# A change to a kernel

A Trainium2 kernel in Tile. Each change is traced through the code before it is run; then its result is given, and at the end why.

## The inputs

From the reference program:

~~~python
D_MODEL = 2048
BATCH = 1
SEQ = 256
DEPTH = 1
DEC_BATCH = 8
DEC_SEQ = 1
PAST_LEN = 2048
PAGE_SIZE = 128
HEAD_DIM = 64
ATT_WIDTH = D_MODEL // 2
N_Q_HEADS = ATT_WIDTH // HEAD_DIM
N_KV_HEADS = 4
GQA_GROUP = N_Q_HEADS // N_KV_HEADS
KV_WIDTH = N_KV_HEADS * HEAD_DIM
RWKV_WIDTH = D_MODEL - ATT_WIDTH
RWKV_HEADS = RWKV_WIDTH // HEAD_DIM
WINDOW = 128
BLOCK = 128
N_BUCKETS = 32
MAX_DISTANCE = 128
DECAY_LORA = 64
AAA_LORA = 64
GATE_LORA = 128
D_FF = 5504
ATT_COLS = ATT_WIDTH + 2 * KV_WIDTH
SHIFT_COLS = 3 * RWKV_WIDTH + DECAY_LORA + AAA_LORA + GATE_LORA
IN_COLS = ATT_COLS + SHIFT_COLS
RMS_EPS = 1e-5
GN_EPS = 64e-5
FFN_RES = 0.5
kernel_name = "hymba_swa_sink_rwkv7_macaron_step"
~~~

The reference program's inputs, by name, type and shape:

~~~text
x_prompt: float32 [1, 256, 2048]
x_sample: float32 [8, 1, 2048]
cache_k: float32 [1, 8, 128, 4, 64]
cache_v: float32 [1, 8, 128, 4, 64]
state_wkv: float32 [1, 8, 16, 64, 64]
state_shift: float32 [1, 8, 3328]
rel_bias: float32 [32, 16]
ffn1_norm: float32 [1, 2048]
ffn1_w_gate: float32 [1, 2048, 5504]
ffn1_w_up: float32 [1, 2048, 5504]
ffn1_w_down: float32 [1, 5504, 2048]
mix_norm: float32 [1, 2048]
w_in: float32 [1, 2048, 4864]
attn_sinks: float32 [1, 16]
shift_mu: float32 [1, 3328]
decay_w0: float32 [1, 1024]
decay_w2: float32 [1, 64, 1024]
aaa_a0: float32 [1, 1024]
aaa_a2: float32 [1, 64, 1024]
gate_g2: float32 [1, 128, 1024]
key_k: float32 [1, 1024]
key_a: float32 [1, 1024]
bonus_r_k: float32 [1, 16, 64]
ln_x_w: float32 [1, 1024]
ln_x_b: float32 [1, 1024]
w_out: float32 [1, 2048, 2048]
ffn2_norm: float32 [1, 2048]
ffn2_w_gate: float32 [1, 2048, 5504]
ffn2_w_up: float32 [1, 2048, 5504]
ffn2_w_down: float32 [1, 5504, 2048]
final_norm: float32 [2048]
~~~

## The kernel

This version passes the check below. Parts that the changes do not touch are left out, as marked.

~~~python
import math
from contextlib import ExitStack, nullcontext
import numpy as np
import concourse.bass as bass
import concourse.tile as tile
from concourse import mybir
F32 = mybir.dt.float32
F32R = mybir.dt.float32r
AF = mybir.ActivationFunctionType
ALU = mybir.AluOpType
AX = mybir.AxisListType
P = 128
NP = 256
NB = 8
T = NP + NB
D = 2048
KD = 16
FF = 5504
NF = 43
NPAIR = 8
NSH = 26
NIN = 38
HALF = (slice(0, 64), slice(64, 128))
PARTS = [8, 7, 7, 7, 7, 7]
BATCH = [2, 2, 2, 2]
CH, NRAW, NHL = 4, 6, 4
NACC, NM = 3, 5
NH, NQ, NT, NLD = 16, 8, 16, 6
ROW = 320
NWARM = 11
NGM, NKR, NUV, NTT, NBT = 10, 5, 3, 2, 5
NSTEP = 4
DWAIT = (11, 11, 11, 3)
PW = (2, 1, 3, 2, 9)
LAG = (8, 7, 7, 7)
ALPHA = math.exp(-0.5)
LKV = 26
SHARE = 14
SEQ = [('b', 0), ('b', 1), ('b', 2), ('b', 3), ('kv', 0), ('kv', 1), ('kv', 2), ('kv', 3), ('q', 0), ('q', 1), ('q', 2), ('q', 3), ('q', 4), ('q', 5), ('q', 6), ('q', 7)]
PASS = [[0,1,2,3],[4,5,6,7],[8,9,10,11,12,13,14,15]]
VG1, VGM, VG2, VGF = 0, 16, 32, 48
VMU, VKK, VKA, VA0, VRK, VLW, VLB, VSK, VSD = 64, 90, 98, 106, 114, 122, 130, 138, 154
NVEC = 155
CID, CBO, CCM, CMK = 0, 128, 256, 384
def body(tc, I, O):
    nc = tc.nc
    V, A, G, TE, SP = nc.vector, nc.scalar, nc.gpsimd, nc.tensor, nc.sync
    cnt = [0]
    big = [None]
    def uid(s):
        cnt[0] += 1
        return f"{s}{cnt[0]}"
    def tt(e, out, a, b, op):
        return e.tensor_tensor(out=out, in0=a, in1=b, op=op)
    def stt(out, a, s, b, op0, op1):
        return V.scalar_tensor_tensor(out=out, in0=a, scalar=s, in1=b, op0=op0, op1=op1)
    def ts(e, out, a, s1, op0, s2=None, op1=None):
        k = {} if op1 is None else dict(op1=op1)
        e.tensor_scalar(out=out, in0=a, scalar1=s1, scalar2=s2, op0=op0, **k)
    def act(out, in_, f, **k):
        return A.activation(out=out, in_=in_, func=f, **k)
    def bc(ap, shape):
        return ap.broadcast_to(list(shape))
    def mm(out, lhsT, rhs, start=True, stop=True, **k):
        return TE.matmul(out, lhsT, rhs, start=start, stop=stop, **k)
    def behind(i):
        tc.add_manual_dep(i.ins, big[0].ins.name, mybir.DependencyInfo(mybir.DependencyClass.NoSync, mybir.DependencyReason.SCHED_ONLY))
        return i
    tasks = []
    def tick(hold=()):
        for g in list(tasks):
            if g not in hold and next(g, tasks) is tasks:
                tasks.remove(g)
    def drain(only, hold=()):
        while any(g in only for g in tasks):
            tick(hold)
    def spawn(g):
        tasks.append(g)
        return g
    def pause(n):
        for _ in range(n):
            yield
    with ExitStack() as ctx:
        cp = ctx.enter_context(tc.tile_pool(name="cp", bufs=1))
        sp = ctx.enter_context(tc.tile_pool(name="sp", bufs=1))
        wp = ctx.enter_context(tc.tile_pool(name="wp", bufs=1))
        pp = ctx.enter_context(tc.tile_pool(name="pp", bufs=1, space=bass.MemoryType.PSUM))
        dp = ctx.enter_context(tc.tile_pool(name="dp", bufs=1, space=bass.MemoryType.DRAM))
        cur = [None]
        def blk(tag, n, dt=F32):
            t = sp.tile([P, n * ROW + (16 if tag == "y" else 0)], dt, tag=tag, bufs=1, name=uid(tag))
            return [t[:, j * ROW:j * ROW + T] for j in range(n)]
        def pairs(*rows):
            return [(t[j], t[j - 1]) for t in rows for j in range(len(t) - 1, 0, -2)]
        def tmp(shape=(P, T), dt=F32):
            pool, n = cur[0]
            return pool.tile(list(shape), dt, tag="t", bufs=n, name=uid("t"))
        def acc():
            return pp.tile([P, 512], F32, tag="acc", bufs=NACC, name=uid("acc"))
        def mp():
            return pp.tile([P, 512], F32, tag="m", bufs=NM, name=uid("m"))
        def chunk(src, n, e, ahead=True):
            w = n * P
            with tc.high_priority() if ahead else nullcontext():
                raw = wp.tile([P, CH * P], F32, tag="raw", bufs=NRAW, name=uid("raw"))
                hi = wp.tile([P, CH * P], F32R, tag="hi", bufs=NHL, name=uid("hi"))
                lo = wp.tile([P, CH * P], F32R, tag="lo", bufs=NHL, name=uid("lo"))
                SP.dma_start(raw[:, :w], src)
                A.copy(hi[:, :w], raw[:, :w])
                tt(e, lo[:, :w], raw[:, :w], hi[:, :w].bitcast(F32), ALU.subtract)
            return hi, lo
        def gemm(ps, src, xs, step=None, rng=None, ahead=True, ready=None, share=False):
            n = len(xs)
            for k0 in range(0, n, CH):
                k1 = min(n, k0 + CH)
                if rng and k0 not in rng:
                    continue
                hi, lo = ready or chunk(src[:, k0 * P:k1 * P], k1 - k0, G if share and k0 // CH % 2 else V, ahead)
                for k in range(k0, k1):
                    xh, xl = xs[k]
                    c = slice((k - k0) * P, (k - k0 + 1) * P)
                    mm(ps[:, :T], hi[:, c], xh, k == 0, False)
                    mm(ps[:, :T], hi[:, c], xl, False, False)
                    big[0] = mm(ps[:, :T], lo[:, c], xh, False, k == n - 1)
                if step:
                    step()
        vec = cp.tile([P, NVEC], F32, name="vec")
        C = cp.tile([P, 512], F32, name="C")
        ss = cp.tile([P, NSH, NB], F32, name="ss")
        ones = cp.tile([P, P], F32, name="ones")
        G.memset(ones, 1.0)
        eps = cp.tile([P, 2], F32, name="eps")
        G.memset(eps[:, 0:1], 1e-5)
        G.memset(eps[:, 1:2], 64e-5)
        act(eps[:, 0:1], eps[:, 0:1], AF.Copy)
        warm = mp()
        for _ in range(NWARM):
            mm(warm[:, :P], ones, ones)
        def vc(i):
            return vec[:, i:i + 1]
        class Norm:
            def __init__(self, col, to=None, sq=None, most=2, gains=None):
                self.gains = vec[:, col:col + KD] if gains is None else gains
                self.most, self.xs, self.sums = most, [], [[], []]
                self.to, self.sq, self.free = to, sq, []
            def split(self, x, pin=False):
                k = len(self.xs)
                g = self.gains[:, k:k + 1]
                hi, lo = self.to[k]
                keep = tc.keep_in_program_order if pin else lambda i: i
                ins = keep(act(hi, x, AF.Copy, scale=g))
                keep(stt(lo, x, g, hi.bitcast(F32), ALU.mult, ALU.subtract))
                self.xs.append((hi, lo))
                return ins
            def square(self, x, e=0, pin=False):
                if not (self.sums[0] or self.sums[1] or self.free):
                    self.free = list(self.sq)
                sq = self.free.pop(0)
                keep = tc.keep_in_program_order if pin else lambda i: i
                if e:
                    keep(tt(V, sq, x, x, ALU.mult))
                else:
                    keep(act(sq, x, AF.Square))
                self.sums[e].append(sq)
                if len(self.sums[e]) == self.most:
                    a, b, *c = self.sums[e]
                    keep(tt((G, V)[e], b, b, a, ALU.add))
                    self.sums[e] = [b, *c]
                    self.free.append(a)
            def rstd(self, r):
                ps = mp()
                p = self.sums[0] + self.sums[1]
                for i, q in enumerate(p):
                    mm(ps[:, :T], ones, q, i == 0, i == len(p) - 1)
                act(r, ps[:, :T], AF.Sqrt, scale=1.0 / D, bias=eps[:, 0:1])
                V.reciprocal(r, r)
                return r
        def early(pi):
            keep = tc.keep_in_program_order
            if pi == 1:
                keep(A.dma_start(vec, I["vec"]))
                keep(A.dma_start(C, I["cst"]))
                keep(A.dma_start(ss, I["shs"]))
        copies = [(n, c, b) for n, c in (("ks", "ck"), ("vs", "cv")) for b in range(NB)]
        def copy_one():
            n, c, b = copies.pop()
            tc.keep_in_program_order(A.dma_start(O[n][b, 0:127, :], I[c][b, 1:128, :]))
        def hblock(nf):
            h = cur[0][0].tile([P, max(PARTS), 2, ROW], F32R, tag="h", bufs=2, name=uid("h"))
            return [(h[:, k, 1, :T], h[:, k, 0, :T]) for k in reversed(range(nf))]
        def ffn(nrm, xr, gu, dn, nxt, load, begin=None, side=None, ready=None):
            rstd = None
            f0 = 0
            for pi, nf in enumerate(PARTS):
# ... lines 195 to 219 left out
                for f in range(f0 + n0 if first else f0, f0 + nf):
                    pgu = [acc(), acc()]
                    if first and f == n0:
                        sq = iter(range(KD))
                        def step():
                            for k in [x for _, x in zip(range(2), sq)]:
                                nrm.square(xr[k], k % 2, True)
# ... lines 227 to 241 left out
                    for j, pg, pu in now:
                        E = V if last else G
# ... lines 244 to 262 left out
        def first_ffn(n2):
            def load(k0):
                return n1.split(xr[k0], True)
            def nxt(o):
                n2.split(xr[o])
                n2.square(xr[o])
                A.dma_start(xsp[o], xr[o])
            with tc.tile_pool(name="f1", bufs=1) as fp:
                cur[0] = (fp, NH)
                x0 = fp.tile([P, KD + T], F32, name="x0")
# ... lines 273 to 278 left out
                for e, j0, j1 in ((A, 1, 2), (SP, 2, 4)):
                    xg = fp.tile([P, j1 - j0, T], F32, name=uid("x"))
                    e.dma_start(xg, I["xT"][:, j0:j1, :])
                    xr += [xg[:, j] for j in range(j1 - j0)]
                def more(q):
                    xg = fp.tile([P, 4, T], F32, tag="x", bufs=3, name=uid("x"))
                    tc.keep_in_program_order(A.dma_start(xg, I["xT"][:, q * 4:q * 4 + 4, :]))
                    xr.extend(xg[:, j] for j in range(4))
                ffn(n1, xr, I["gu1"], I["dn1"], nxt, load, more, None, first)
        def dec_state(fp, XR):
# ... lines 289 to 291 left out
            def bj(i):
                return bc(XR[:, i:i + 1, :], shp)
            for k in range(64 // n):
                r = slice(k * n, k * n + n)
                S, t1, t2 = (fp.tile(list(shp), F32, tag="sd", bufs=9, name=uid("sd")) for _ in range(3))
# ... lines 297 to 299 left out
                keep(tt(V, S, S, bj(1), ALU.mult))
                keep(tt(V, t2, bc(XR[:, 0, r].unsqueeze(2), shp), bj(2), ALU.mult))
                keep(tt(V, S, S, t2, ALU.subtract))
                keep(tt(V, S, S, t1, ALU.add))
                yield
                SP.dma_start(O["wkvs"][:, r, :], S)
        def mixing(n2, n3, XD, XR):
            with tc.tile_pool(name="mx", bufs=1) as mx:
                cur[0] = (mx, NT)
                return mixing_body(mx, n2, n3, XD, XR)
        def mixing_body(mx, n2, n3, XD, XR):
            def fix(shape, name):
                return mx.tile(list(shape), F32, name=name)
            def ring(shape, tag, bufs):
                return mx.tile(list(shape), F32, tag=tag, bufs=bufs, name=uid(tag))
            def load(src, shape):
                t = ring(shape, "ld", NLD)
                SP.dma_start(t, src)
                return t
            ident, bo, cm = C[:, CID:CID + P], C[:, CBO:CBO + P], C[:, CCM:CCM + P]
            msk = C[:, CMK:CMK + P]
            keep = fix((P, NP), "keep")
            G.memset(keep, 1.0)
            G.memset(keep.rearrange("p (c t) -> p c t", c=4)[:, :, 0:1], 0.0)
            shc = fix((P, NSH, NB + 1), "shc")
            wc = fix((P, NPAIR, 4), "wc")
            tw = fix((65, T), "tw")
            G.memset(tw[64:65, :], 1.0)
            rs = fix((P, T), "rs")
            PJ = [fix((P, 268), f"pj{i}") for i in range(3)]
# ... lines 330 to 337 left out
            less = fix((P, 8), "less")
            ts(V, less, half[:, 0:8], -1.0, ALU.mult, 1.0, ALU.add)
            mu = vec[:, VMU:VMU + NSH]
            ts(V, nmu, mu, -1.0, ALU.mult, 1.0, ALU.add)
            tt(V, ss, ss, bc(mu.unsqueeze(2), (P, NSH, NB)), ALU.mult)
            qd = fix((P, 2, NB, 4), "qd")
            nbat = len(BATCH)
            scr = [dp.tile([BATCH[b] * 16, 1024], F32, tag=f"sa{b}", name=f"sa{b}") for b in range(nbat)]
            mixed = [None] * 16
            have = [False]
            def win(t):
                ps = acc()
                gemm(ps, I["win"][t], n2.xs, tick, share=t >= SHARE)
                if not have[0]:
                    n2.rstd(rs)
                    have[0] = True
                return ps
            def shifted(t, d):
                ps = win(t)
                pj = PJ[t % 3]
                with tc.high_priority():
                    tt(V, pj[:, 1:1 + T], ps[:, :T], rs, ALU.mult)
                G.tensor_copy(shc[:, t, :], pj[:, NP:NP + NB + 1])
                act(d[:, :NP], pj[:, 0:NP], AF.Copy, scale=vc(VMU + t))
                A.copy(d[:, NP:], ss[:, t, :])
                stt(d, pj[:, 1:1 + T], nmu[:, t:t + 1], d, ALU.mult, ALU.add)
                return d
            la, sgl = fix((P, T), "la"), fix((P, T), "sgl")
            class Batch:
                pass
            def c4(x):
                return x[:, :NP].rearrange("p (c t) -> p c t", c=4)
            def prep(p, bt, k, xrr, xk, xv):
                lw = load(I["lw"][p], (P, 256))
                zp = mp()
                mm(zp[:, :T], lw[0:65, 0:P], tw[0:65, :])
                ap = mp()
                mm(ap[:, :T], lw[:, P:2 * P], la)
                sg, a = tmp(), tmp()
                act(sg, zp[:, :T], AF.Tanh, scale=0.5)
                ts(G, sg, sg, 0.5, ALU.mult, 0.5, ALU.add)
                act(a, ap[:, :T], AF.Tanh, scale=0.5, bias=half[:, 8 + p:9 + p])
                kk, b = tmp(), tmp()
                act(kk, xk, AF.Copy, scale=vc(VKK + p))
                act(b, kk, AF.Square)
                yield from pause(PW[0])
                nps = mp()
                mm(nps[:, :T], bo, b)
                V.reciprocal(b, nps[:, :T])
                W, Wi = tmp((P, 4, 65)), tmp((P, 4, 64))
                V.tensor_tensor_scan(Wi.rearrange("p c t -> p (c t)"), keep, sg[:, :NP], 0.0, ALU.mult, ALU.add)
                G.memset(W[:, :, 0:1], 1.0)
                act(W[:, :, 1:65], Wi, AF.Exp, scale=-ALPHA)
                act(Wi, Wi, AF.Exp, scale=ALPHA)
                tc.keep_in_program_order(act(XD[:, 1, p, :], sg[:, NP:T], AF.Exp, scale=-ALPHA))
                G.tensor_copy(wc[:, p, :], W[:, :, 64])
                yield from pause(PW[1])
                rk = tmp((P, T + 2 * NB))
                stt(b, b, 1e24, kk, ALU.min, ALU.mult)
                stt(b, a, 1.0, b, ALU.add, ALU.mult)
                act(a, a, AF.Identity, scale=half[:, p:p + 1], bias=less[:, p:p + 1])
                kx = a
                tt(V, kx, a, xk, ALU.mult)
                stt(rk[:, :T], xrr, vc(VRK + p), kx, ALU.mult, ALU.mult)
                yield
                BK, KR = ring((P, 4, 3, 64), "bk", 2), ring((P, 3, 4, 64), "kr", NKR)
# ... lines 404 to 406 left out
                s4 = (P, 4, 2, 64)
                tt(V, BK[:, :, 0:3:2, :], bc(c4(b).unsqueeze(2), s4), bc(Wi.unsqueeze(2), s4), ALU.mult)
                tt(V, BK[:, :, 1, :], c4(kx), Wi, ALU.mult)
                ts(G, XD[:, 6, p, :], kk[:, NP:T], 0.5, ALU.mult)
                for i, src in ((2, b), (3, xv), (4, kx), (5, xrr)):
                    G.tensor_copy(XD[:, i, p, :], src[:, NP:T])
                dq = rk[:, T:].rearrange("p (s b) -> p s b", s=2)
                tt(G, XD[:, 7, p, :], XD[:, 1, p, :], XD[:, 5, p, :], ALU.mult)
                tt(G, dq, XD[:, 2:5:2, p, :], bc(XD[:, 5:6, p, :], (P, 2, NB)), ALU.mult)
                vp = mp()
                for tb in range(2):
# ... lines 418 to 461 left out
                BT = ring((P, 4, P), "BT", NBT)
# ... lines 463 to 483 left out
            def newbatch(i):
                bt = Batch()
                n = BATCH[i]
                bt.i, bt.n, bt.left, bt.p0, bt.near = i, n, n, sum(BATCH[:i]), 0
                bt.KR, bt.bv = [None] * n, [None] * n
                bt.Gm = [[None, None] for _ in range(n)]
                bt.BT = [None] * n
                bt.UV = ring((P, 4, n, P), "uv", NUV)
                return bt
            def chain(bt):
# ... lines 494 to 499 left out
                X = ring((ng * nr, 32, 32), "X", 1)
                Y = ring((ng * nr, nj, 32), "Xt", 1)
                SP.dma_start(X.rearrange("p s t -> p (s t)"), bc(scr[bt.i].unsqueeze(1), (nr, ng, 1024)))
                for g in range(ng):
                    SP.dma_start(Y.rearrange("(r g) j t -> g r j t", g=ng)[g],
                                 scr[bt.i].rearrange("r (j g t) -> g r j t", g=ng, t=32)[g])
                TT = ring((P, n * 4, 64), "TT", NTT)
                for h in range(2):
                    G.memset(TT[h * 64 + 32:h * 64 + 64, :, 0:32], 0.0)
                yield from pause(DWAIT[bt.i])
                for s in range(1, 31):
                    m, w = -(-s // ng), 31 - s
                    t = ring((ng * nr, m, w), "st", 2)
                    shp = (ng * nr, m, w)
                    keep = behind if s == 1 else lambda i: i
                    keep(tt(V, t, bc(X[:, s:s + 1, s + 1:], shp), bc(Y[:, :m, s:s + 1], shp), ALU.mult))
                    tt(V, Y[:, :m, s + 1:], Y[:, :m, s + 1:], t, ALU.add)
                    if s % NSTEP == 0:
                        yield
                YT = X[:, 0:nj, :]
                V.transpose(YT, Y)
                W, PT = ring((P, n, 3, 64), "W", 1), ring((P, n, 3, 64), "PT", 1)
                TN = PT.rearrange("p k c t -> p (k c t)")[:, :n * 128].rearrange("p (m t) -> p m t", t=32)
                tt(V, TN.rearrange("p m (j g) -> p m j g", g=ng), YT.rearrange("p j (m g) -> p m j g", g=ng),
                   bc(unit.rearrange("p (j g) -> p j g", g=ng).unsqueeze(1), (P, n * 4, nj, ng)), ALU.add)
                V.transpose(TT[:, :, 32:64], TN)
                for h in range(2):
                    x = h * 64
                    V.transpose(TT[x:x + 32, :, 0:32], TN[x:x + 32])
                yield from pause(LAG[bt.i])
                ps = mp()
                for k in range(n):
# ... lines 532 to 537 left out
                for h in range(2):
                    r = slice(h * 64 + 32, h * 64 + 64)
                    A.copy(zs[r], ps[r, :n * P].rearrange("p (c t) -> p c t", t=32))
                yield
                ps = mp()
                for j in range(4 * n):
                    for h in range(2):
                        r = slice(h * 64 + 32, h * 64 + 64)
                        mm(ps[h * 64:h * 64 + 32, j * 32:j * 32 + 32], zs[r, j, :], TT[r, j, 32:64])
                for h in range(2):
                    r = slice(h * 64, h * 64 + 32)
                    A.copy(TT[r, :, 32:64], ps[r, :n * P].rearrange("p (c t) -> p c t", t=32))
                yield from pause(2)
                Ys = [yb[bt.p0 + k] for k in range(n)]
                uv = bt.UV
                N = ring((P, n, 4, 64), "N", 1)
                ub, wb = mp(), mp()
                for k in range(n):
                    for c in range(4):
                        x = (k * 4 + c) * 64
                        for h in range(2):
                            r, o = HALF[h], HALF[1 - h]
                            mm(ub[o, x:x + 64], TT[r, k * 4 + c, :], bt.KR[k][r, 2, c, :])
                            if c:
                                mm(wb[r, x:x + 64], TT[r, k * 4 + c, :], bt.KR[k][r, 0, c, :])
                v = wb[:, :n * 256].rearrange("p (k c t) -> p k c t", k=n, c=4)
                A.copy(W, v[:, :, 1:4, :])
                v = ub[:, :n * 256].rearrange("p (k c t) -> p c k t", k=n, c=4)
                for h in range(2):
                    (V.tensor_copy, A.copy)[h](uv[HALF[h], :, :, HALF[h]], v[HALF[1 - h]])
                yield from pause(2)
                pb, gb = mp(), mp()
                for k in range(n):
                    for c in range(1, 4):
                        x = (k * 3 + c - 1) * 64
                        for h in range(2):
                            r, o = HALF[h], HALF[1 - h]
                            mm(pb[o, x:x + 64], W[r, k, c - 1, :], bt.BT[k][r, c, r])
                            mm(gb[r, x:x + 64], W[r, k, c - 1, :], bt.Gm[k][h][r, c, 64:128])
                v = pb[:, :n * 192].rearrange("p (k c t) -> p k c t", k=n, c=3)
                for h in range(2):
                    A.copy(PT[HALF[h]], v[HALF[1 - h]])
                v = gb[:, :n * 192].rearrange("p (k c t) -> p k c t", k=n, c=3)
                for k in range(n):
                    tt(V, bt.KR[k][:, 1, 1:4, :], v[:, k], bt.KR[k][:, 1, 1:4, :], ALU.add)
                pN, pY = mp(), mp()
                for k in range(n):
                    for c in range(4):
                        x = (k * 4 + c) * 64
                        for h in range(2):
                            r = HALF[h]
                            mm(pN[r, x:x + 64], bt.BT[k][:, c, r], uv[:, c, k, r])
                for k in range(n):
                    for c in range(4):
                        x = (k * 4 + c) * 64
                        for h in range(2):
                            mm(pY[HALF[1 - h], x:x + 64], uv[:, c, k, HALF[h]], bt.Gm[k][h][:, c, 64:128],
                               k + c == 0, c == 0, skip_group_check=True)
                tt(V, N, pN[:, :n * 256].rearrange("p (k c t) -> p k c t", k=n, c=4),
                   bc(wc[:, bt.p0:bt.p0 + n, :].unsqueeze(3), (P, n, 4, 64)), ALU.mult)
                yield
                S = N[:, :, 0, :]
                for c in range(1, 4):
                    ps = mp()
                    for k in range(n):
                        x = (k * 4 + c) * 64
                        for h in range(2):
                            r, o = HALF[h], HALF[1 - h]
                            mm(ps[r, k * 64:k * 64 + 64], PT[r, k, c - 1, :], S[r, k])
                            mm(pY[o, x:x + 64], S[r, k], bt.KR[k][r, 1, c, :], False, True, skip_group_check=True)
                    Z, Sn = ring((P, n, 64), "Z", 2), ring((P, n, 64), "S", 3)
                    for k in range(n):
                        stt(Z[:, k], S[:, k], wc[:, bt.p0 + k, c:c + 1], N[:, k, c, :], ALU.mult, ALU.add)
                    for k in range(n):
                        stt(Sn[:, k], ps[:, k * 64:k * 64 + 64], wc[:, bt.p0 + k, c:c + 1], Z[:, k], ALU.mult, ALU.add)
                    S = Sn
                    yield
                for k in range(n):
                    for h in range(2):
                        (A.copy, V.tensor_copy)[h](Ys[k][HALF[h], :NP], pY[HALF[1 - h], k * NP:(k + 1) * NP])
                    A.copy(Ys[k][:, NP:T], XD[:, 7, bt.p0 + k, :])
                for k in range(n):
                    A.dma_start(O["wkvp"][bt.p0 + k], S[:, k])
                g2s = [load(I["g2"][bt.p0 + k], (P, P)) for k in range(n)]
                gps = []
                gs = [gnorm(Ys[k]) for k in range(n)]
                for _ in range(PW[3] + 1):
                    for g in gs:
                        next(g)
                    yield
                for k in range(n):
                    p, o = bt.p0 + k, Ys[k]
                    gp = mp()
                    mm(gp[:, :T], g2s[k], sgl)
                    stt(o, o, vc(VLW + p), bt.bv[k], ALU.mult, ALU.add)
                    stt(o, o, vc(VLB + p), gp[:, :T], ALU.add, ALU.mult)
                    mixed[p] = o
                if len(bts) == nbat and bt is bts[-1]:
                    spawn(turned())
                yield
            def turned():
                yield from pause(3)
                ps, xt = mp(), mp()
                for i in range(5):
                    TE.transpose((ps, xt)[i > 3][0:64, i % 4 * P:i % 4 * P + P], XD[:, i, :, :], ident)
                yield
                for h in range(2):
                    A.copy(XR[HALF[h], 0:4], ps[0:64].rearrange("p (c t) -> p c t", c=4)[:, :, HALF[h]])
                    A.copy(XR[HALF[h], 4], xt[0:64, HALF[h]])
                yield
            def gnorm(y):
                yp = mp()
                mm(yp[:, :T], cm, y)
                r = tmp()
                act(r, yp[:, :T], AF.Square)
                yield from pause(PW[3])
                vp = mp()
                mm(vp[:, :T], bo, r)
                act(r, vp[:, :T], AF.Sqrt, scale=1.0 / 64, bias=eps[:, 1:2])
                V.reciprocal(r, r)
                tt(V, y, yp[:, :T], r, ALU.mult)
                yield
            kT, Vt = [None] * 2, [None] * 2
            dkv = fix((P, 2, 2, NB), "dkv")
            kvn = [None] * 2
            def kvtask(w, p, xs):
                for h in range(2):
                    r = HALF[h]
                    A.dma_start(O[("kp", "vp")[w]][p, r], xs[h % len(xs)][r, P:NP])
                    G.tensor_copy(dkv[r, w, p, :], xs[h % len(xs)][r, NP:T])
                yield
                x = xs[0]
                tp = mp()
                TE.transpose(tp[0:8, 256:384], dkv[:, w, p, :], ident)
                if w:
                    for tb in range(2):
                        TE.transpose(tp[:, tb * P:(tb + 1) * P], x[:, tb * P:(tb + 1) * P], ident)
                    Vt[p] = kvb[4 + p][:, :256].rearrange("p (c t) -> p c t", c=2)
                    A.copy(Vt[p], tp[:, :256].rearrange("p (c t) -> p c t", c=2))
                if p == 0:
                    kvn[w] = tmp((8, 256))
                A.copy(kvn[w][:, p * P:(p + 1) * P], tp[0:8, 256:384])
                if p:
                    A.dma_start(O[("ks", "vs")[w]][:, 127, :], kvn[w])
            def softmax(s, mxv, sinks, n):
                nm, sm, es = (ring((P, 4), "st" + x, 6) for x in "abc")
                ts(V, nm[:, :n], mxv[:, :n], -1.0, ALU.mult)
                for j in range(n):
                    act(s[j], s[j], AF.Exp, bias=nm[:, j:j + 1], accum_out=sm[:, j:j + 1])
                w = n // len(sinks)
                for h, x in enumerate(sinks):
                    act(es[:, h * w:(h + 1) * w], nm[:, h * w:(h + 1) * w], AF.Exp, bias=x)
                tt(V, sm[:, :n], sm[:, :n], es[:, :n], ALU.add)
                V.reciprocal(sm[:, :n], sm[:, :n])
                for j in range(n):
                    if j < 2:
                        ts(V, s[j], s[j], sm[:, j:j + 1], ALU.mult)
                    else:
                        act(s[j], s[j], AF.Copy, scale=sm[:, j:j + 1])
            def attend(t, q):
                p = t // 4
                G.tensor_copy(qd[:, p, :, t % 4], q[:, NP:T])
                bs = [load(I["bias"][(2 * p + h) * 4 + t % 4], (P, 256)) for h in range(2)]
                yield
                spp = [mp(), mp()]
                for h in range(2):
                    mm(spp[h][:, 0:256], q[:, P:NP], kT[p][h][:, 0:NP])
                    mm(spp[h][:, 256:384], q[:, 0:P], kT[p][h][:, 0:P])
                sc = [(tmp((P, 256)), tmp((P, P))) for h in range(2)]
                mxv = ring((P, 4), "mxv", 6)
                for h, sps in enumerate(spp):
                    s1, s0 = sc[h]
                    head = (2 * p + h) * 4 + t % 4
                    for s, a, b, j in ((s1, sps[:, 0:256], bs[h], 0), (s0, sps[:, 256:384], bs[h][:, P:256], 1)):
                        V.tensor_tensor_reduce(out=s, in0=a, in1=b, op0=ALU.add, op1=ALU.max, scale=1.0,
                                               scalar=vc(VSK + head), accum_out=mxv[:, 2 * h + j:2 * h + j + 1])
                softmax([x for y in sc for x in y], mxv, [vc(VSK + (2 * p + h) * 4 + t % 4) for h in range(2)], 4)
                yield
                yield from pause(PW[4])
                for s1, s0 in sc:
                    tp = mp()
                    TE.transpose(tp[:, 0:P], s0, ident)
                    TE.transpose(tp[:, P:2 * P], s1[:, 0:P], ident)
                    TE.transpose(tp[:, 2 * P:3 * P], s1[:, P:256], ident)
                    A.copy(s1, tp[:, 0:256])
                    V.tensor_copy(s0, tp[:, 256:384])
                yield
                pt = sc
                op = mp()
                for h in range(2):
                    mm(op[:, h * 256:h * 256 + 256], Vt[p][:, 0, :], pt[h][0], True, False)
                    mm(op[:, h * 256 + P:h * 256 + 256], Vt[p][:, 1, :], pt[h][1], False, True)
                for h in range(2):
                    A.copy(q[HALF[h], :NP], op[HALF[h], h * 256:h * 256 + 256])
                mixed[8 + t] = q
# ... lines 733 to 735 left out
            def dec_scores(p):
                yield
                qb = qbs[p]
                G.memset(qb, 0.0)
                for h in range(2):
                    r = HALF[h]
                    G.tensor_copy(qb[r, :, h, :], qd[r, p])
                yield
                sps = mp()
                sv = sps[:, :64].rearrange("p (h x) -> p h x", h=2)
                for b in range(0, NB, 2):
                    kc = load(I["kc"][p, b // 2], (P, 2, P))
                    for j in range(2):
                        mm(sv[:, :, (b + j) * 4:(b + j) * 4 + 4], kc[:, j, :], qb[:, b + j])
                    if b % 4 == 2:
                        yield
                A.copy(sd.rearrange("p (h x) -> p h x", h=2)[:, :, p * 32:p * 32 + 32], sv)
            def dec_attend(att, scores):
# ... lines 754 to 767 left out
                mxv = ring((P, 4), "mxv", 6)
                V.tensor_tensor_reduce(out=s, in0=s2[:, 0:129], in1=bd, op0=ALU.add, op1=ALU.max, scale=1.0,
                                       scalar=vc(VSD), accum_out=mxv[:, 0:1])
                softmax([s], mxv, [vc(VSD)], 1)
# ... lines 772 to 776 left out
                pt = sd
                A.copy(pt, tp[:, 0:P])
                pn = mp()
                mm(pn[:, 0:P], ones, dg)
                od = qbs[1].rearrange("p b h i -> p (b h i)").rearrange("p (a b i) -> p a b i", a=2, i=4)
                for p in range(2):
                    for h in range(2):
                        r = HALF[h]
                        x = h * 64 + p * 32
                        tt(V, od[r, p], pn[r, x:x + 32].rearrange("p (b i) -> p b i", i=4),
                           bc(dkv[r, 1, p, :].unsqueeze(2), (64, NB, 4)), ALU.mult)
                yield
                op = mp()
# ... lines 790 to 798 left out
                for h in range(2):
                    r = HALF[h]
                    tt(V, of[r], ov[r, h, :], of[r], ALU.add)
                odv[0] = od
            shifted(0, la)
            act(tw[0:64, :], la[0:64, :], AF.Tanh)
            shifted(1, sgl)
            act(sgl, sgl, AF.Tanh, scale=0.5)
            ts(G, sgl, sgl, 0.5, ALU.mult, 0.5, ALU.add)
            bat, att, bts, scores = [], [], [], []
            for kind, i in SEQ:
                if kind == "b":
                    bt = newbatch(i)
                    for k in range(BATCH[i]):
                        p = bt.p0 + k
                        x = [shifted(2 + 3 * p + j, tmp()) for j in range(3)]
                        spawn(prep(p, bt, k, *x))
                    bat.append(spawn(chain(bt)))
                    bts.append(bt)
                    if len(bat) == len(BATCH):
                        A.dma_start(O["sh"], shc)
                elif kind == "kv":
                    w, p = i // 2, i % 2
                    ps = win(LKV + i)
                    if w:
                        xs = (tmp(),)
                        with tc.high_priority():
                            tt(V, xs[0], ps[:, :T], rs, ALU.mult)
                    else:
                        xs = (kvb[2 * p], kvb[2 * p + 1])
                        kT[p] = xs
                        for h in range(2):
                            G.memset(xs[h][HALF[1 - h], :], 0.0)
                            with tc.high_priority():
                                tt(V, xs[h][HALF[h], :], ps[HALF[h], :T], rs[HALF[h], :], ALU.mult)
                    spawn(kvtask(w, p, xs))
                else:
                    ps = win(LKV + 4 + i)
                    q = ob[i]
                    with tc.high_priority():
                        stt(q, ps[:, :T], 0.125, rs, ALU.mult, ALU.mult)
                    att.append(spawn(attend(i, q)))
                    if i % 4 == 3:
                        scores.append(spawn(dec_scores(i // 4)))
                    if len(att) == 8:
                        att.append(spawn(dec_attend(list(att), scores)))
            n2.xs = None
            xr = blk("x1", 8) + blk("x0", 8)
            for o in range(KD):
                SP.dma_start(xr[o], xsp[o])
            def split(i, to):
                hi, lo = to
                n = T if i < 8 else NP
                A.copy(hi[:, :n], mixed[i][:, :n])
                tt((G, V)[i % 2], lo[:, :n], mixed[i][:, :n], hi[:, :n].bitcast(F32), ALU.subtract)
                mixed[i] = (hi, lo)
            def need(ks):
                return [g for i, g in enumerate(bat) if any(k // 2 == i for k in ks)] + (att[:8] if max(ks) > 7 else [])
            k0 = 0
            late = []
            n3.to = pairs(blk("y", 8, F32R))
            for pi, ks in enumerate(PASS):
                drain(need(ks))
                if ks[0] > 7:
                    late.append(blk("kv", 6, F32R))
                to = pairs(*(late + xs4[:2] if ks[0] > 7 else xs4[pi:pi + 1]))
                with tc.high_priority():
                    for k, t in zip(ks, to):
                        split(k, t)
                if ks[0] > 7:
                    drain(att)
                    with tc.high_priority():
                        for k in ks:
                            hi, lo = mixed[k]
                            src = odv[0][:, (k - 8) // 4, :, k % 4]
                            A.copy(hi[:, NP:], src)
                            tt((G, V)[k % 2], lo[:, NP:], src, hi[:, NP:].bitcast(F32), ALU.subtract)
                for o in range(KD):
                    ps = acc()
                    gemm(ps, I["wout"][o, :, k0 * P:(k0 + len(ks)) * P], [mixed[k] for k in ks], tick)
                    with tc.high_priority():
                        tt(V, xr[o], ps[:, :T], xr[o], ALU.add)
                    if pi == len(PASS) - 1 and o < CH:
                        n3.split(xr[o])
                for k in ks:
                    mixed[k] = None
                k0 += len(ks)
            drain(list(tasks))
            n3.to += pairs(blk("o", 8, F32R), *late, *xs4[:2])
            return xr
        def second_ffn(n3, xr, XR):
            fin = Norm(VGF, most=3)
            def load(k):
                if k >= CH:
                    n3.split(xr[k], True)
            with tc.tile_pool(name="f2", bufs=1) as fp:
                cur[0] = (fp, NH)
                ys = [fp.tile([P, 4, T], F32, tag="y", bufs=4, name=uid("y")) for _ in range(4)]
                rt = fp.tile([88, 48], F32, name="rt")
                sq = fp.tile([P, NQ, T], F32, name="sq")
                n3.sq = fin.sq = [sq[:, j] for j in range(NQ)]
                def nxt(o):
                    fin.square(xr[o])
                    if o == 0:
                        act(rt[:, 7:8], fin.sums[0][0][0:88, 0:1], AF.Sqrt)
                    act(ys[o // 4][:, o % 4], xr[o], AF.Copy, scale=vc(VGF + o))
                side = dec_state(fp, XR)
                ffn(n3, xr, I["gu2"], I["dn2"], nxt, load, None, side)
                assert next(side, side) is side
                p = fin.sums[0]
                sm, rp, hot = mp(), mp(), mp()
                for i, q in enumerate(p):
                    for j in range(3):
                        mm(sm[0:88, j:j + 1], q[:, j * 88:j * 88 + 88], ones[:, 0:1], i + j == 0, i == 1, skip_group_check=True)
                for _ in range(3):
                    mm(hot[:, :P], ones, p[1][:, :P])
                act(rt[:, 0:3], sm[0:88, 0:3], AF.Sqrt, scale=1.0 / D, bias=eps[0:88, 0:1])
                V.reciprocal(rt[:, 0:3], rt[:, 0:3])
                for j in range(3):
                    mm(rp[:, j * 88:j * 88 + 88], bc(rt[:, j:j + 1], (88, P)), C[0:88, CID:CID + 88])
                rb, again = tmp(), mp()
                for j in range(3):
                    mm(again[:, j * 88:j * 88 + 88], bc(rt[:, j:j + 1], (88, P)), C[0:88, CID:CID + 88])
                A.copy(rb, again[:, :T])
                for i, (e, o, n) in enumerate(((V, 0, 1), (V, 1, 1), (V, 2, 2), (V, 4, 4), (G, 8, 1), (V, 9, 2), (G, 11, 1), (V, 12, 3), (G, 15, 1))):
                    y = ys[o // 4][:, o % 4:o % 4 + n]
                    r = rb if e is G else rp[:, :T]
                    tt(e, y, y, bc(r.unsqueeze(1), (P, n, T)), ALU.mult)
                    (SP, A)[i % 2].dma_start(O["yT"][:, o:o + n, :], y)
        xsp = [dp.tile([P, T], F32, tag=f"xsp{o}", name=f"xsp{o}") for o in range(KD)]
        xs4 = [blk(f"x{i}", 8, F32R) for i in (3, 2, 1, 0)]
        kvb, ob, yb = blk("kv", 6), blk("o", 8), blk("y", 8)
        n2, n3 = Norm(VGM, pairs(*xs4), ob), Norm(VG2)
        first_ffn(n2)
        with tc.tile_pool(name="dx", bufs=1) as dx:
            XD = dx.tile([P, 8, NPAIR, NB], F32, name="XD")
            XR = dx.tile([P, 5, 64], F32, name="XR")
            second_ffn(n3, mixing(n2, n3, XD, XR), XR)
OUTS = dict(yT=(P, KD, T), kp=(2, P, P), vp=(2, P, P), ks=(NB, P, 256), vs=(NB, P, 256),
            wkvp=(NPAIR, P, 64), wkvs=(P, 64, 64), sh=(P, NSH, NB + 1))
def _sources():
    att, o = 1536, []
    t = lambda s: np.arange(s, s + P)
    o += [t(att + 3072), t(att + 3200)]
    for p in range(8):
        o += [t(att + j * 1024 + p * P) for j in range(3)]
    o += [t(1024), t(1152), t(1280), t(1408)]
    for q in range(8):
        o.append(_qcols(q))
    return np.concatenate(o)
def _qcols(t):
    p, i = t // 4, t % 4
    return np.concatenate([np.arange(h * 64, h * 64 + 64) for h in (8 * p + i, 8 * p + 4 + i)])
def _buckets():
    n = np.arange(0, 129)
    large = 16 + (np.log(np.maximum(n, 1) / 16.0) / math.log(8.0) * 16).astype(np.int64)
    return np.where(n < 16, n, np.minimum(large, 31))
# ... lines 956 to 1000 left out
def unlay(o):
    y = o["yT"].transpose(2, 1, 0).reshape(T, D)
    kv = lambda x: np.ascontiguousarray(x.reshape(2, 2, 64, P).transpose(3, 0, 1, 2)).reshape(1, 1, P, 4, 64)
    wp = o["wkvp"].reshape(16, 64, 64).transpose(0, 2, 1)[None, None]
    ws = o["wkvs"].reshape(2, 8, NB, 64, 64).transpose(2, 1, 0, 3, 4).reshape(1, NB, 16, 64, 64)
    sh = np.empty((9, NSH * P), np.float32)
    sh[:, _sources()[:NSH * P] - 1536] = o["sh"].transpose(2, 1, 0).reshape(9, NSH * P)
    c = np.ascontiguousarray
    return (c(y[None, :NP]), c(y[NP:, None]), kv(o["kp"]), kv(o["vp"]), c(wp), c(sh[None, None, 0]),
            c(o["ks"].reshape(1, NB, P, 4, 64)), c(o["vs"].reshape(1, NB, P, 4, 64)), c(ws), c(sh[None, 1:]))
def kernel(**inputs):
    import concourse.bacc as bacc
    from concourse.bass_utils import run_bass_kernel_spmd
    arrays = layout({k: np.asarray(v) for k, v in inputs.items()})
    nc = bacc.Bacc("TRN2", target_bir_lowering=False, num_devices=1, dynamic_dma_scratch_size=1024)
    I = {k: nc.dram_tensor("in_" + k, v.shape, mybir.dt.from_np(v.dtype), kind="ExternalInput").ap()
         for k, v in arrays.items()}
    O = {k: nc.dram_tensor("out_" + k, s, F32, kind="ExternalOutput").ap() for k, s in OUTS.items()}
    with tile.TileContext(nc, schedule_with_timeline_sim=True) as tc:
        body(tc, I, O)
    r = run_bass_kernel_spmd(nc, [{"in_" + k: v for k, v in arrays.items()}], core_ids=[0])
    return unlay({k: np.asarray(r.results[0]["out_" + k]) for k in OUTS})
~~~

## The check

Each version is built for the chip and then run in the instruction-level simulator with its race detector on. The run must end, and the outputs must be finite and agree with the reference within bounds. A version can fail by a data race, a semaphore race, a deadlock, NaN or inf, wrong values, a read of memory that it has not written, or a refusal by the build. The simulator fills memory that was never written with NaN and refuses most reads of bytes that still belong to an earlier tile. Tile gives a tile its slot at its first write; tiles of one tag take their slots in the order in which the code first writes them, while other ready work may be reordered; a deadlock over slots is found when the kernel is built.

## Change 1, to the kernel above

~~~diff
--- before.py
+++ after.py
@@ -29,15 +29,19 @@
 ROW = 320
 NWARM = 11
 NGM, NKR, NUV, NTT, NBT = 10, 5, 3, 2, 5
-NSTEP = 4
-DWAIT = (11, 11, 11, 3)
-PW = (2, 1, 3, 2, 9)
-LAG = (8, 7, 7, 7)
+LAG = (11, 7, 7, 7)
+P1 = 1
+P2 = 3
+TURN = 2
+SMALL = (1, 1, 1, 0)
+HOP = (2, 2)
+NSTEP = 5
+DWAIT = (11, 10, 11, 3)
+PW = (2, 1, 3, 3, 9)
 ALPHA = math.exp(-0.5)
 LKV = 26
-SHARE = 14
-SEQ = [('b', 0), ('b', 1), ('b', 2), ('b', 3), ('kv', 0), ('kv', 1), ('kv', 2), ('kv', 3), ('q', 0), ('q', 1), ('q', 2), ('q', 3), ('q', 4), ('q', 5), ('q', 6), ('q', 7)]
-PASS = [[0,1,2,3],[4,5,6,7],[8,9,10,11,12,13,14,15]]
+SEQ = [('b', 0), ('b', 1), ('b', 2), ('kv', 0), ('kv', 1), ('kv', 2), ('kv', 3), ('q', 0), ('q', 1), ('q', 2), ('q', 3), ('b', 3), ('q', 4), ('q', 5), ('q', 6), ('q', 7)]
+PASS = [[0, 1, 2, 3], [8, 9, 10, 11, 12, 13, 14, 15], [4, 5, 6, 7]]
 VG1, VGM, VG2, VGF = 0, 16, 32, 48
 VMU, VKK, VKA, VA0, VRK, VLW, VLB, VSK, VSD = 64, 90, 98, 106, 114, 122, 130, 138, 154
 NVEC = 155
@@ -109,13 +113,13 @@
                 A.copy(hi[:, :w], raw[:, :w])
                 tt(e, lo[:, :w], raw[:, :w], hi[:, :w].bitcast(F32), ALU.subtract)
             return hi, lo
-        def gemm(ps, src, xs, step=None, rng=None, ahead=True, ready=None, share=False):
+        def gemm(ps, src, xs, step=None, rng=None, ahead=True, ready=None):
             n = len(xs)
             for k0 in range(0, n, CH):
                 k1 = min(n, k0 + CH)
                 if rng and k0 not in rng:
                     continue
-                hi, lo = ready or chunk(src[:, k0 * P:k1 * P], k1 - k0, G if share and k0 // CH % 2 else V, ahead)
+                hi, lo = ready or chunk(src[:, k0 * P:k1 * P], k1 - k0, V, ahead)
                 for k in range(k0, k1):
                     xh, xl = xs[k]
                     c = slice((k - k0) * P, (k - k0 + 1) * P)
@@ -347,7 +351,7 @@
             have = [False]
             def win(t):
                 ps = acc()
-                gemm(ps, I["win"][t], n2.xs, tick, share=t >= SHARE)
+                gemm(ps, I["win"][t], n2.xs, tick)
                 if not have[0]:
                     n2.rstd(rs)
                     have[0] = True
@@ -365,6 +369,18 @@
             la, sgl = fix((P, T), "la"), fix((P, T), "sgl")
             class Batch:
                 pass
+            def sums(sq):
+                sm = mp()
+                for j in range(3):
+                    mm(sm[0:88, j * 2:j * 2 + 2], sq[:, j:T:3], bo[:, 0:P:64])
+                return sm[0:88, 0:6].rearrange("p (j h) -> p h j", h=2)
+            def spread(s, to):
+                d = dp.tile([2, T], F32, tag=uid("dr"), name=uid("dr"))
+                SP.dma_start(d.rearrange("h (p j) -> p h j", j=3), s)
+                yield from pause(HOP[0])
+                for h in range(2):
+                    behind(SP.dma_start(to[HALF[h]], bc(d[h:h + 1], (64, T))))
+                yield from pause(HOP[1])
             def c4(x):
                 return x[:, :NP].rearrange("p (c t) -> p c t", c=4)
             def prep(p, bt, k, xrr, xk, xv):
@@ -547,7 +563,7 @@
                 for h in range(2):
                     r = slice(h * 64, h * 64 + 32)
                     A.copy(TT[r, :, 32:64], ps[r, :n * P].rearrange("p (c t) -> p c t", t=32))
-                yield from pause(2)
+                yield from pause(P1)
                 Ys = [yb[bt.p0 + k] for k in range(n)]
                 uv = bt.UV
                 N = ring((P, n, 4, 64), "N", 1)
@@ -564,8 +580,8 @@
                 A.copy(W, v[:, :, 1:4, :])
                 v = ub[:, :n * 256].rearrange("p (k c t) -> p c k t", k=n, c=4)
                 for h in range(2):
-                    (V.tensor_copy, A.copy)[h](uv[HALF[h], :, :, HALF[h]], v[HALF[1 - h]])
-                yield from pause(2)
+                    (A.copy, V.tensor_copy)[h](uv[HALF[h], :, :, HALF[h]], v[HALF[1 - h]])
+                yield from pause(P2)
                 pb, gb = mp(), mp()
                 for k in range(n):
                     for c in range(1, 4):
@@ -620,8 +636,8 @@
                     A.dma_start(O["wkvp"][bt.p0 + k], S[:, k])
                 g2s = [load(I["g2"][bt.p0 + k], (P, P)) for k in range(n)]
                 gps = []
-                gs = [gnorm(Ys[k]) for k in range(n)]
-                for _ in range(PW[3] + 1):
+                gs = [gnorm(Ys[k], SMALL[bt.i]) for k in range(n)]
+                for _ in range(PW[3] + 1 + SMALL[bt.i] * sum(HOP)):
                     for g in gs:
                         next(g)
                     yield
@@ -636,7 +652,7 @@
                     spawn(turned())
                 yield
             def turned():
-                yield from pause(3)
+                yield from pause(TURN)
                 ps, xt = mp(), mp()
                 for i in range(5):
                     TE.transpose((ps, xt)[i > 3][0:64, i % 4 * P:i % 4 * P + P], XD[:, i, :, :], ident)
@@ -645,11 +661,21 @@
                     A.copy(XR[HALF[h], 0:4], ps[0:64].rearrange("p (c t) -> p c t", c=4)[:, :, HALF[h]])
                     A.copy(XR[HALF[h], 4], xt[0:64, HALF[h]])
                 yield
-            def gnorm(y):
+            def gnorm(y, small):
                 yp = mp()
                 mm(yp[:, :T], cm, y)
                 r = tmp()
                 act(r, yp[:, :T], AF.Square)
+                if small:
+                    A.copy(y, yp[:, :T])
+                    yield from pause(PW[3])
+                    s = ring((88, 2, 3), "s", 4)
+                    act(s, sums(r), AF.Sqrt, scale=1.0 / 64, bias=eps[0:88, 1:2])
+                    V.reciprocal(s, s)
+                    yield from spread(s, r)
+                    tt(V, y, y, r, ALU.mult)
+                    yield
+                    return
                 yield from pause(PW[3])
                 vp = mp()
                 mm(vp[:, :T], bo, r)
@@ -815,8 +841,6 @@
                         spawn(prep(p, bt, k, *x))
                     bat.append(spawn(chain(bt)))
                     bts.append(bt)
-                    if len(bat) == len(BATCH):
-                        A.dma_start(O["sh"], shc)
                 elif kind == "kv":
                     w, p = i // 2, i % 2
                     ps = win(LKV + i)
@@ -838,6 +862,8 @@
                     with tc.high_priority():
                         stt(q, ps[:, :T], 0.125, rs, ALU.mult, ALU.mult)
                     att.append(spawn(attend(i, q)))
+                    if i == 5:
+                        behind(A.dma_start(O["sh"], shc))
                     if i % 4 == 3:
                         scores.append(spawn(dec_scores(i // 4)))
                     if len(att) == 8:
@@ -856,12 +882,13 @@
                 return [g for i, g in enumerate(bat) if any(k // 2 == i for k in ks)] + (att[:8] if max(ks) > 7 else [])
             k0 = 0
             late = []
+            more = blk("e", 2, F32R)
             n3.to = pairs(blk("y", 8, F32R))
             for pi, ks in enumerate(PASS):
                 drain(need(ks))
                 if ks[0] > 7:
                     late.append(blk("kv", 6, F32R))
-                to = pairs(*(late + xs4[:2] if ks[0] > 7 else xs4[pi:pi + 1]))
+                to = pairs(*(late + [xs4[1], more] if ks[0] > 7 else xs4[:1]))
                 with tc.high_priority():
                     for k, t in zip(ks, to):
                         split(k, t)
@@ -884,7 +911,7 @@
                     mixed[k] = None
                 k0 += len(ks)
             drain(list(tasks))
-            n3.to += pairs(blk("o", 8, F32R), *late, *xs4[:2])
+            n3.to += pairs(blk("o", 8, F32R), *late, xs4[1], more)
             return xr
         def second_ffn(n3, xr, XR):
             fin = Norm(VGF, most=3)
~~~

### Trace

1. Hunks in order.
 - Constants: LAG, NSTEP, DWAIT and PW change; P1, P2, TURN, SMALL and HOP are new; SHARE goes. SEQ moves `('b', 3)` behind `('q', 3)`. PASS becomes 0-3, 8-15, 4-7.
 - `gemm`/`win`: the `share` argument goes, so every lo subtraction runs on V.
 - New `sums` (one `m` bank) and `spread` (a DRAM tile with a fresh tag, SP DMAs).
 - `chain`: pauses P1 and P2; the `uv` evacuation engines are swapped; the gnorm trip count changes.
 - `turned`: pause 2.
 - `gnorm`: a small path with ring `s` (88,2,3), 4 bufs.
 - The `O["sh"]` store moves to q index 5.
 - Tail: new block `e` (2 rows, F32R), a new choice of `to`, a new `n3.to`.

2. Shapes in `sums`. `sq[:, j:T:3]` has 264/3 = 88 columns, so the output has 88 partitions. `bo[:, 0:P:64]` is columns 0 and 64, giving (88, 2). Columns 2j and 2j+1 hold token 3p+j for each half. `rearrange("p (j h) -> p h j", h=2)` gives (88,2,3), equal to `s`. The old `mm(vp[:, :T], bo, r)` used all 128 columns of the same `bo`, and these two represent the halves. Does the second start flag destroy the first result? The Trainium skill's PSUM page says `first_mm` clears bits, not data, and each j is complete in its own columns. Closed.

3. `spread`. `d.rearrange("h (p j) -> p h j", j=3)` maps (p,j) to 3p+j, matching step 2. Each of two DMAs broadcasts row h over 64 partitions of `r`, so all 128x264 elements are written. Is `d` written before it is read? `d` is a tile of `dp`, written by the first DMA and read by the next two, so Tile holds the read for the write's completion; queue order alone would not suffice, as the skill's DMA page says. `r` was read by the three matmuls of `sums`, and the overwrite waits on them. `uid("dr")` is called once for the tag and once for the name, so no two calls share a tag.

4. Value of the small path. `A.copy(y, yp[:, :T])` stores the centred value after `mm(yp[:, :T], cm, y)` has read y; that WAR is on one tile. `act(s, sums(r), AF.Sqrt, scale=1.0 / 64, bias=eps[0:88, 1:2])` and the reciprocal compute what the wide path computed. `tt(V, y, y, r, ALU.mult)` has two SBUF inputs both starting at partition 0. No DMA touches PSUM.

5. Generator trips. Small path: pause 3, HOP 2+2, one yield: 8. Caller: `PW[3] + 1 + 1*4` = 8. Wide path (batch 3): 3+1 = 4, caller 4. The last `next` stops at the yield after the multiply, before `stt(o, o, ...)`, so no StopIteration and no missing step.

6. `behind` on DMAs. It adds a NoSync edge to the most recent gemm matmul, already emitted, so no cycle arises. Data waits are separate and remain. For `O["sh"]`: q index 5 follows `('b', 3)` in SEQ, so all 26 `shc` columns are written by code before the store.

7. Could slots with bufs=1 deadlock, as LAG[0] grew to 11? Take base 0 at chain 0's DMA step. DWAIT resumes at 11; `s % 5` yields 6 times, so `PT` is written at 17; LAG to 28; the zs yield 29; P1 30; P2 33 (pN, pY); then c=1,2,3 at 34, 35, 36, the last `PT` read. Chain 1's base is 24 ticks later (six wins of four ticks); its `PT` comes at 24+10+6 = 40. 36 precedes 40. Part of the chain is left out (between `ps = mp()` and the zs copies); a yield or two there still fits. Chain 2: PT at 48+17 = 65 against chain 1's last read at 24+10+6+7+1+1+3+3 = 55. Chain 3 starts still later. No inversion.

8. Rings `BT`, `kr` (5 bufs). The sixth pair is p5, whose prep starts 48 ticks after p1's and writes KR 4 ticks in. With p1's prep lasting L ticks, chain 0's last KR read is L+36 after p1's start, against 52. L up to about 15 fits; prep is partly left out. The printed part before KR takes four ticks. Old count was L+34 or so, hence a shift of two.

9. Tag `t` (16 slots) with b3 among the attends. Count ticks from the spawn of q0; attend i holds 4 tiles from 4i+2 to 4i+13. At tick 16 (first x of p6) q1, q2, q3 hold 12, plus 1 = 13. At 20: 8+2; at 24: 4+3 = 7. At 28 prep p6 holds at most 10, p7's first x 1, two `r`: at most 13. q4's scores arrive at 42, when p7's prep has already passed its KR step. Three overlapping attends again hold 12, and chain 3's `r` comes after about tick 70. The printed lines stay below 16; bonus tiles are in left-out lines.

10. PSUM tag `m` (5 banks). In the small path yp is finished in its own step and `sm` is read at once, so less is held than before. Batch 3 holds two yp for three ticks; with a pY and one ps that is 4. `A.copy`/`V.tensor_copy` on `ub` are only exchanged; Tile serializes two engines on a bank.

11. Tail buffers. Pass 0: `xs4[:1]` gives 4 pairs. Pass 1: late 3, `xs4[1]` 4, `more` 1: 8 pairs for 8 indices. Pass 2: `xs4[:1]` again, whose readers in pass 0 precede it. `xr` takes tags x1 and x0, which are `xs4[2]` and `xs4[3]`, untouched here. `n3.to`: 4 + 4 + 3 + 4 + 1 = 16 = KD. The `y` reuse is first written by `n3.split` in pass 2, after `split` has read the last `yb` rows.

12. Readiness. `need([8..15])` names batches 4 to 7, none existing, plus `att[:8]`; `drain(att)` then completes `odv`. `need([4..7])` names batches 2 and 3. `n = T if i < 8 else NP` goes by index, not pass.

13. `k0`: pass 1 reads wout columns 4P to 12P for indices 8-15. Does the host array follow? layout is left out. The loop walks columns in PASS order by a running `k0` rather than by `ks[0]`, which fits a host side ordered by PASS; no printed line shows a mismatch.

14. Space. Growth is 2*320*4 = 2560 bytes for `e` and 4 small `s` slots, 128 bytes. A sum: wp 28672; cp about 4032; sp with `e` 71744; dx 3328; mx printed fixed tiles about 9.8 KB; ld 6144, bk 6144, kr 15360, BT 10240, uv 12288, Gm taken as 2048 each 20480, chain rings about 17.4 KB, t 16*1120 = 17920. That is near 223.5 KB of 229376 bytes, less the 1024-byte DMA scratch. The left-out tiles (qbs, sd, nmu, half, unit) and small statistics add some 2 KB. The total cannot be formed exactly; by this estimate it fits narrowly.

15. Weighing. No fault is established. Open risks: space first, because the build would meet it, then the wout order, then a slot count hidden in prep. The riskiest new access is the broadcast read of `d` into `r`; it is closed by `d` being a `dp` tile whose write Tile tracks. The forecast is a pass.

Verdict before the run: it passes the check (chance of passing: 74 in 100).

### Result

The version passed the check.

## Why change 1 passed

A near version read memory that it had not written, or went out of bounds:

~~~text
RuntimeError: Attempt to read data for sbuf tensor shc_10401 (id: 1779) accessed memory that's potentially conflicting with
  - h1317_7018 (line 193, 
~~~

From that version to this one:

~~~diff
--- before.py
+++ after.py
@@ -863,5 +863,5 @@
                         stt(q, ps[:, :T], 0.125, rs, ALU.mult, ALU.mult)
                     att.append(spawn(attend(i, q)))
-                    if i == 1:
+                    if i == 5:
                         behind(A.dma_start(O["sh"], shc))
                     if i % 4 == 3:
~~~

The easiest place to break was the moved store `A.dma_start(O["sh"], shc)`. It reads all `NSH = 26` columns of `shc`. Each `shifted` call fills one of them with `G.tensor_copy(shc[:, t, :], ...)`: 2 from the first two calls, 6 per batch. The new SEQ puts `('b', 3)` after `('q', 3)`. Its pairs p = 6 and 7 therefore write columns `2 + 3 * p + j` = 20 to 25 only then.

The line that keeps this right is `if i == 5:`. q index 5 comes after `('b', 3)` and `('q', 4)`, so every column has a writer earlier in the code, and Tile makes the store wait for it. `behind` adds only a NoSync edge and could not supply the six columns.

The near version differs only in `if i == 1:`. There the store is traced before batch 3 exists, so columns 20 to 25 have no earlier write. The message names a read of `shc_10401` conflicting with `h1317_7018`: those bytes still belong to an `h` tile, likely from the first FFN's closed pool. The message does not name the reading instruction, but the store is the only printed reader of `shc` and the one differing line moves that store. The rule is the check's own, confirmed by the message: most reads of bytes that still belong to an earlier tile are refused. No run on a chip is shown.

The trace in hindsight. Step 6 decided it: `('q', 5)` follows `('b', 3)`, so "all 26 `shc` columns are written by code before the store"; 2 + 4*6 = 26. Step 15 named the broadcast read of `d` as the riskiest access, though the near version's run shows that the `shc` store was the one that broke.

Steps 7, 8 and 9 rested on left-out lines of chain and prep, step 13 on the left-out host layout, and step 14 on unseen tiles and an assumed Gm size. The result settles for this version that the build found room and no slot deadlock, and that the wout columns match the PASS order.

To carry over. When a list of work is reordered and a store of a shared tile is moved, count which items write each column of that tile and confirm that the last of them stands before the store in the code; a NoSync edge on the store does not replace a missing earlier write.
